# A change to a kernel

A Trainium2 kernel in Tile. Each change is traced through the code before it is run; then its result is given, and at the end why.

## The inputs

From the reference program:

~~~python
D_MODEL = 1024
BATCH = 1
SEQ = 1024
DEPTH = 1
N_MEM = 256
GM_GROUPS = 4
GM_DIM = 128
GM_CHUNK = 128
GM_WIDTH = GM_GROUPS * GM_DIM
DN_HEADS = 4
DN_DK = 128
DN_DV = 128
DN_CHUNK = 64
CONV_W = 4
DN_QK = DN_HEADS * DN_DK
DN_V = DN_HEADS * DN_DV
MIX_WIDTH = GM_WIDTH + DN_V
D_FF = 4 * D_MODEL
XA_HEADS = 4
XA_DIM = D_MODEL // XA_HEADS
EPS = 1e-6
IN_SIZES = (GM_WIDTH, GM_WIDTH, DN_QK, DN_QK, DN_V, DN_V, DN_HEADS, DN_HEADS)
D_IN = 2 * GM_WIDTH + 2 * DN_QK + 2 * DN_V + 2 * DN_HEADS
D_MIX = D_MODEL
W_POOL = D_MIX // 4
W_SCONV = D_MIX // 4
W_CONF = D_MIX // 4
W_ATTN = D_MIX // 4
POOL_WINDOWS = (2, 4, 8, 16)
N_POOL_GROUPS = len(POOL_WINDOWS)
POOL_GROUP = W_POOL // N_POOL_GROUPS
SCONV_K = 3
CONF_K = 31
N_HEADS = 4
HEAD_V = W_ATTN // N_HEADS
HEAD_QK = HEAD_V // 2
SPLIT_SIZES = (W_POOL, W_SCONV, W_SCONV, W_SCONV, W_CONF, W_CONF, W_ATTN, W_ATTN, W_ATTN)
D_IN_2 = sum(SPLIT_SIZES)
D_FF_2 = ((8 * D_MODEL + 3 * 256 - 1) // (3 * 256)) * 256
def setup_inputs(seed=0):
    out = dict(first_inputs(seed))
    for name, value in second_inputs(seed + 1).items():
        if name != "x":
            out[name + "_2"] = value
    return out
def setup_inputs(seed=0):
    import zlib
    import numpy as np
    out = dict(_drawn_inputs(seed))
    spreads = {}
    factors = {'gm_ln_g': 8.0,
     'gm_ln_b': 7.494,
     'gm_bs': 5.808,
     'dn_onorm': 5.759,
     'norm_xa': 8.0,
     'norm_mem': 8.0,
     'norm_ffn': 2.83,
     'conf_dw_b_2': 5.957,
     'conf_ln_g_2': 3.995,
     'conf_ln_b_2': 8.0,
     'q_norm_g_2': 8.0,
     'k_norm_g_2': 8.0,
     'lam_q1_2': 41.648,
     'lam_k1_2': 41.424,
     'lam_q2_2': 6.651,
     'lam_k2_2': 178.248,
     'subln_g_2': 3.502,
     'pool_scale_2': 2.856,
     'norm2_g_2': 3.102,
     'rel_bias_2': 2.68}
    for name, (base, spread) in spreads.items():
        noise = np.random.default_rng([zlib.crc32(name.encode()), seed]).standard_normal(out[name].shape)
        drawn = base * np.exp(spread * noise) if base else spread * noise
        out[name] = __import__('jax').numpy.asarray(drawn.astype(out[name].dtype))
    for name, factor in factors.items():
        out[name] = (out[name] * factor).astype(out[name].dtype)
    return out
~~~

## The kernel

This version passes the check below. Parts that the changes do not touch are left out, as marked.

~~~python
import math
from contextlib import ExitStack
import concourse.bass as bass
import concourse.tile as tile
from concourse import mybir
F32 = mybir.dt.float32
I32 = mybir.dt.int32
F32R = mybir.dt.float32r
BF16 = mybir.dt.bfloat16
AF = mybir.ActivationFunctionType
ALU = mybir.AluOpType
AX = mybir.AxisListType
S = 1024
D = 1024
KT = D // 128
NT = S // 128
NM = 256
EPS = 1e-6
# ... lines 19 to 28 left out
G_MIX, G_XA, G_MEM, G_FFN, G_FIN, G_N1, G_N2 = 0, 8, 16, 24, 32, 40, 48
G_CONV, G_ONORM, G_POOL, G_SC, G_CW, G_CB, G_CG, G_CBB, G_QG, G_KG = 56, 104, 105, 107, 113, 175, 177, 179, 181, 182
G_GG, G_GB, G_SUB = 183, 187, 191
G_N = 192
B_DT, B_AL, B_LAM = 0, 4, 8
B_N = 136
PRI = 200
QD = 2
MN = 1
YA = 2
FS = 9
FE = 16
FAR = 4
NL = 5
# ... lines 43 to 49 stand in the diff
class Event:
    def __init__(self):
        self.done = False
        self.aps = []
    def set(self, *aps):
        self.done = True
        self.aps = list(aps)
class Clock:
    LAT = {"tensor": 0.07, "vector": 0.13, "scalar": 0.13, "gpsimd": 0.1, "dma": 0.0}
    def __init__(self):
# ... lines 60 to 64 left out
        self.psum = set()
# ... lines 66 to 71 left out
    def opened(self, name, tag, bufs):
        ring = self.ring.setdefault(tag, [])
        if len(ring) >= bufs:
            old = ring[-bufs]
            self.read[name] = max(self.read.get(old, 0.0), self.seen(old, None))
        ring.append(name)
# ... lines 78 to 80 left out
    def note(self, eng, op, args, kw):
        aps = [a for a in list(args) + list(kw.values()) if isinstance(a, bass.AP)]
        if not aps:
            return
        outs = [aps[0]] + [kw[k] for k in ("accum_out",) if k in kw]
        ins = [a for a in aps[1:] if a is not kw.get("accum_out")]
        n = max(self.size(a) for a in aps[:2])
        start = max([self.seen(a.tensor.name, eng) for a in aps] + [self.read.get(a.tensor.name, 0.0) for a in outs])
        if op == "dma_start":
# ... lines 90 to 94 left out
            self.t["dma"] = max(self.t["dma"], start + 1.5) + self.size(aps[0]) * min(128, aps[0].shape[0]) * 4 / 360e3
            end = self.t["dma"] + 1.7
        else:
            e = eng
            if eng == "tensor":
                w, x = aps[1], aps[2]
# ... lines 101 to 111 left out
            if self.shared(eng, op, ins):
                begin = self.held(eng, begin)
                mine = self.port[eng]
                mine.append((begin, begin + dur))
# ... lines 116 to 136 left out
    def when(self, needs):
        r = 0.0
        for x in needs:
            if isinstance(x, tuple):
                tag, bufs, n = x
                ring = self.ring.get(tag, [])
                if len(ring) + n > bufs:
                    old = ring[n - bufs - 1]
                    r = max(r, self.read.get(old, 0.0), self.seen(old, None))
            elif isinstance(x, Event):
                if not x.done:
                    return None
                r = max(r, self.when(x.aps))
# ... lines 150 to 152 left out
class Eng:
# ... lines 154 to 157 left out
    def __getattr__(self, op):
        f = getattr(self._e, op)
        def call(*args, **kw):
            self._c.note(self._n, op, args, kw)
            ins = f(*args, **kw)
            if self._w:
                past = self._past
                past.append(ins.ins)
# ... lines 166 to 176 left out
class Kern:
    def __init__(self, ctx, tc, ins, outs):
# ... lines 179 to 182 left out
        pool = lambda n, b, **k: ctx.enter_context(tc.tile_pool(name=n, bufs=b, **k))
# ... lines 184 to 191 left out
        self.psm = self.psx.enter_context(tc.tile_pool(name="psm", bufs=8 - NB, space=bass.MemoryType.PSUM))
# ... lines 193 to 198 left out
        self.gv = self.pc.tile([128, G_N], F32, name="gv")
# ... lines 200 to 202 left out
        nc.scalar.activation(one, one, AF.Copy)
    def spawn(self, gen, prio=0):
        self.tasks.append([prio, len(self.tasks) + self.n, gen, []])
        self.n += 1
# ... lines 207 to 227 left out
    def u(self, p, dt=F32, shape=(128, 1024)):
        t = self.pu.tile(list(shape), dt, tag="u", name=self.nm(p))
        return t
# ... lines 231 to 235 left out
    def small(self, p, cols, dt=F32, tag=None, bufs=None):
        bufs = bufs or (4 if cols <= 8 else 2)
        return self.ps1.tile([128, cols], dt, tag=tag or f"{p}{cols}", name=self.nm(p), bufs=bufs)
# ... lines 239 to 242 left out
    def ring(self, t, tag, bufs):
        self.clock.opened(t.tensor.name, tag, bufs)
# ... lines 245 to 252 left out
    def store(self, dst, src, ev=None):
        yield [src]
        self.nc.sync.dma_start(dst, src)
        if ev:
            ev.set(src)
    def load_split(self, src, p, to, key, ev, need=()):
# ... lines 259 to 263 left out
        ev.set(*to[key])
    def plan(self):
        i = self.i
        p = []
        w = lambda a, kt=8: p.append((a, kt))
        m2 = lambda a: p.append((a.rearrange("p m k c -> p (m k) c"), 8))
# ... lines 270 to 277 left out
        self.wfar = set(range(len(p) + FS, len(p) + FE))
        self.wvec = set(range(len(p), len(p) + 16, 2)) | {0}
# ... lines 280 to 294 left out
        for name, j in ORDER2:
            for mt in tiles[name](j):
                w(i["w_in_2"][mt])
# ... lines 298 to 301 left out
        self.wstops.append(len(p))
        for q in range(11):
            for n in ("w_gate", "w_up"):
                self.pairs.append((i[n][2 * q], i[n][2 * q + 1]))
# ... lines 306 to 313 left out
        self.wstops.append(len(p))
        self.pat, self.pops = 0, {}
    def wload(self, j, part=None):
        if part:
            if j not in self.wraw:
                self.wraw[j] = self.pw.tile([128, 8, 128], F32, tag="raw", name=self.nm("wr"), bufs=2)
            self.nc.sync.dma_start(self.wraw[j][:, part], self.wplan[j][0][:, part])
            return
        if j < self.wstops[0] and j not in self.wraw:
            a, kt = self.wplan[j]
            if j in self.wfar:
                raw = self.u("wr").rearrange("p (k c) -> p k c", c=128)
            else:
                raw = self.pw.tile([128, kt, 128], F32, tag="raw", name=self.nm("wr"), bufs=2)
            self.wraw[j] = raw
            (self.nc.sync if j < 3 else self.nc.scalar).dma_start(raw, a)
    def wsplit(self, j, parts=None):
        if j < self.wstops[0] and (parts or j not in self.wready):
            raw, kt = self.wraw[j], self.wplan[j][1]
# ... lines 333 to 336 left out
            else:
                hi, lo = (self.pw.tile([128, kt, 128], F32R, tag=p, name=self.nm(p), bufs=2) for p in ("wh", "wl"))
            eng = self.nc.vector if j in self.wvec else self.nc.gpsimd
            for s in parts or [slice(0, kt)]:
                self.nc.scalar.activation(hi[:, s], raw[:, s], AF.Copy)
                eng.tensor_tensor(lo[:, s], raw[:, s], hi[:, s].bitcast(F32), ALU.subtract)
# ... lines 343 to 360 left out
    def split(self, src, hi, lo, gain=None):
        nc = self.nc
        if gain is None:
            nc.scalar.activation(hi, src, AF.Copy)
            nc.vector.tensor_tensor(lo, src, hi.bitcast(F32), ALU.subtract)
        else:
            nc.scalar.activation(hi, src, AF.Copy, scale=gain)
# ... lines 368 to 392 left out
    def pair_load(self, j, own=False):
        self.praw = [self.u("pr") if own else self.pw.tile([128, 1024], F32, tag="raw", name=self.nm("pr"), bufs=2) for _ in range(2)]
        for t, a in zip(self.praw, self.pairs[j]):
            self.nc.sync.dma_start(t, a.rearrange("p k c -> p (k c)"))
    def pair_prep(self, j, more, early=False):
        nc = self.nc
        ops = self.pops[j] = {}
        r0, r1 = self.praw
        self.praw = None
        half = lambda x, n: x[:, n * 512:n * 512 + 512]
        ring = lambda p: self.pw.tile([128, 8, 128], F32R, tag=p, name=self.nm(p), bufs=2).rearrange("p k c -> p (k c)")
        def put(src, names, own):
# ... lines 405 to 408 left out
            nc.scalar.activation(hi, src, AF.Copy)
# ... lines 410 to 415 left out
        nc.vector.tensor_tensor(half(sa, 0), half(r1, 0), half(r1, 1), ALU.add)
# ... lines 417 to 420 left out
        nc.vector.tensor_tensor(half(sb, 0), half(r0, 0), half(r1, 0), ALU.subtract)
# ... lines 422 to 427 left out
        nc.scalar.activation(half(t, 0), half(r1, 1), AF.Copy)
        nc.gpsimd.tensor_tensor(half(t, 1), half(r1, 1), half(t, 0).bitcast(F32), ALU.subtract)
        ops[4] = (half(t, 0), half(t, 1))
        del t, r0, r1
# ... lines 432 to 434 left out
    def pair(self, j, blk, more, c11, c12, c2, first=False, need=()):
# ... lines 436 to 442 left out
        def prod(n, ps, start):
            w = ops.pop(n)
            for k in range(4):
                yield [blk.ev[n][k], *w] + ([self.free_s()] if start and k == 0 else [])
# ... lines 447 to 454 left out
                if not more:
                    blk.X[n][k] = None
                    blk.ev[n][k].aps = []
# ... lines 458 to 466 left out
        with urgent():
            nc.scalar.activation(t[:, :512], a[0], AF.Copy)
# ... lines 469 to 519 left out
    def stream_on(self):
# ... lines 521 to 524 left out
        self.ev_last.set()
# ... lines 526 to 529 left out
        self.ev_room.set()
        yield
    class Blocks:
        def __init__(self, k, gcol, pool=()):
            self.k, self.gcol, self.pool = k, gcol, pool
            self.X = {n: [None] * 4 for n in range(1, 8)}
            self.ev = {n: [Event() for _ in range(4)] for n in range(1, 8)}
            self.n, self.done, self.acc = 0, 0, k.u("acc")
            self.g, self.ev_g = [None] * 8, [Event() for _ in range(8)]
            self.xd = k.dram("xd", [8, 128, 1024])
            self.ev_xd = [Event() for _ in range(8)]
            self.rb = Event()
            self.col = self.row = None
        def put(self, name, i, hi, lo):
            self.X[name][i] = (hi, lo)
            self.ev[name][i].set(hi, lo)
        def add(self, x):
# ... lines 547 to 549 left out
            k.spawn(k.store(self.xd[n], x, self.ev_xd[n]), 2)
        def build(self, n, x):
# ... lines 552 to 554 left out
            nc.scalar.activation(g, x, AF.Copy, scale=k.gv[:, self.gcol + n:self.gcol + n + 1])
            if n % 2 == 0:
                t = k.u("b1", F32R)
                nc.scalar.activation(half(t, 0), half(g, 0), AF.Copy)
                self.g[n] = g
                self.ev_g[n].set(g)
# ... lines 561 to 564 left out
            else:
                h, l = k.u("b2h", F32R), k.u("b2l", F32R)
                nc.scalar.activation(h, g, AF.Copy)
# ... lines 568 to 573 left out
                self.ev_g[n - 1].aps = []
# ... lines 575 to 578 left out
                nc.scalar.activation(h, ta, AF.Copy)
# ... lines 580 to 588 left out
                nc.scalar.activation(h, tb, AF.Copy)
# ... lines 590 to 595 left out
            if self.done:
                yield [self.acc]
            k.sumsq(self.acc, x, self.done == 0, eng=nc.gpsimd if n in self.pool else None)
# ... lines 599 to 601 left out
        def rows(self):
            k = self.k
            yield [self.acc]
            self.col = yield from k.rms_col(self.acc, D)
            self.row = k.u("rb")
            yield from k.tok_bcast(self.col, self.row)
# ... lines 608 to 614 left out
        self.hs, self.got, self.xs = {}, [Event() for _ in range(32)], [None] * 8
# ... lines 616 to 633 left out
    def hidden_down(self, sizes, hd, ev, done):
        at = [sum(sizes[:c]) for c in range(len(sizes))]
        hs, xs = self.hs, self.xs
# ... lines 637 to 651 left out
        self.xs = None
    def down(self, kt, hs, xs, done=None, there=()):
        nc = self.nc
        m = 8 // kt
        for q in range(8 // m):
            wh, wl = self.wnext()
            for j in range(m):
                mt = q * m + j
# ... lines 660 to 664 left out
    def rsqrt(self, v, cols):
        nc = self.nc
        y = self.small("ry", cols)
        q = self.small("rq", cols)
        p = self.small("rp", cols)
        yield [v]
        nc.vector.tensor_scalar(y.bitcast(I32), v.bitcast(I32), -0.5, 1597463007.0, ALU.mult, ALU.add)
        for _ in range(2):
            yield [y]
            nc.vector.tensor_tensor(q, y, y, ALU.mult)
            yield [q]
            nc.vector.tensor_tensor(q, q, v, ALU.mult)
            yield [q]
            nc.vector.tensor_scalar(p, q, 0.375, -1.25, ALU.mult, ALU.add)
            yield [p]
            nc.vector.tensor_tensor(p, p, q, ALU.mult)
            yield [p]
            nc.vector.scalar_tensor_tensor(y, p, 1.875, y, ALU.add, ALU.mult)
        yield [y]
        return y
    def colsum(self, acc, nt=NT):
        ps = self.s("cs")
# ... lines 687 to 693 left out
        ps = self.s(p)
# ... lines 695 to 697 left out
    def tok_bcast(self, col, out, nt=NT):
        nc = self.nc
        for h in range(0, nt, 4):
            yield [col]
            n = min(4, nt - h)
            ps = self.s("tb")
            for t in range(n):
                nc.tensor.transpose(ps[:, t * 128:t * 128 + 128], col[:, h + t:h + t + 1].broadcast_to([128, 128]), self.ident)
            nc.scalar.activation(out[:, h * 128:(h + n) * 128], ps[:, :n * 128], AF.Copy)
    def tokensum(self, acc, p):
        v = self.small(p, 8)
        for half in range(2):
            yield [acc, self.free_s()]
            pt = self.transpose4(acc, half, "cs")
            self.nc.vector.tensor_reduce(v[:, half * 4:half * 4 + 4], pt.rearrange("p (t d) -> p t d", d=128), AX.X, ALU.add)
        return v
    def rms_col(self, acc, d, nt=NT):
        nc = self.nc
        if nt == NT:
            v = yield from self.tokensum(acc, "v")
            nc.vector.tensor_scalar(v, v, 1.0 / d, EPS, ALU.mult, ALU.add)
        else:
            ps = self.colsum(acc, nt)
            v = self.small("v", nt)
            nc.vector.tensor_scalar(v, ps[:, :nt], 1.0 / d, EPS, ALU.mult, ALU.add)
        return (yield from self.rsqrt(v, nt))
    def sumsq(self, acc, x, first, gain=None, eng=None):
# ... lines 725 to 733 left out
        ps = self.s(p)
# ... lines 735 to 768 left out
    def memory_norm(self):
# ... lines 770 to 772 left out
        acc = self.u("macc")
# ... lines 774 to 920 left out
    def post_qkv(self, h, part, xc, nrm):
        nc, gv = self.nc, self.gv
# ... lines 923 to 929 left out
        nc.scalar.activation(y, xc, AF.Copy, scale=gv[:, cw + 3:cw + 4])
# ... lines 931 to 997 left out
        if part == 0:
            self.QT[h], self.E[h] = self.E[h], None
            self.ev_q[h].set(self.QT[h])
        else:
            self.AT[h] = AT
            self.ev_k[h].set(AT)
    def delta(self):
# ... lines 1005 to 1020 left out
        tz = self.small("tz", 256, tag="vn256", bufs=3)
        for j in range(31):
            n, m = j + 1, 31 - j
            tv = tz[:, :n * m].rearrange("p (c i) -> p c i", i=m)
            nc.vector.tensor_tensor(tv, Zv[:, 0:n, j:j + 1].broadcast_to([128, n, m]),
                                    Lv[:, j:j + 1, j + 1:32].broadcast_to([128, n, m]), ALU.mult)
# ... lines 1027 to 1044 left out
        for hp in range(2):
# ... lines 1046 to 1053 left out
            nc.scalar.activation(P_[:, hp * 512:hp * 512 + 512], pP, AF.Copy)
        for hp in range(2):
# ... lines 1056 to 1063 left out
            for j in range(2):
                for c2 in range(2):
# ... lines 1066 to 1069 left out
                    else:
                        nc.scalar.activation(dst, src, AF.Copy, scale=-1.0)
        del DN, P_
        c64 = lambda x: x.rearrange("p (c i) -> p c i", i=64)
        for hp in range(2):
            XP = self.u("XP")
            for step in range(3):
                for j in range(2):
# ... lines 1078 to 1090 left out
                    if step == 0:
                        nc.scalar.activation(lo, ps[0:64], AF.Copy)
                    elif step == 1:
                        nc.scalar.activation(up, ps[64:128], AF.Copy)
# ... lines 1095 to 1101 left out
    def scan(self, hp, XT):
# ... lines 1103 to 1107 left out
        for t in range(NT):
# ... lines 1109 to 1119 left out
            if t:
                pa = self.s("pa")
                rt = self.small("rr", 256, bufs=4)
# ... lines 1123 to 1133 left out
            vn = self.small("vn", 256, bufs=3)
            nc.vector.tensor_tensor(d2(vn), d2(pb[:, 256:512]),
                                    self.bf2.rearrange("p (h t) -> p h t", t=8)[:, 2 * hp:2 * hp + 2, t:t + 1].broadcast_to([128, 2, 128]), ALU.mult)
            yield [vn]
            if t < NT - 1:
                for j, h, o, o2 in J:
                    nc.tensor.matmul(pb[:, o], vk[:, o2], vn[:, o], start=True, stop=True)
                sn = self.small("st", 256, tag="state", bufs=4)
# ... lines 1142 to 1148 left out
            if t:
                for j, h, o, o2 in J:
                    nc.scalar.activation(ot[:, o], pa[:, o2], AF.Copy, scale=self.edec[:, h * 8 + t:h * 8 + t + 1])
# ... lines 1152 to 1155 left out
            else:
                nc.scalar.activation(ot, pb[:, 256:512], AF.Copy)
# ... lines 1158 to 1163 left out
    def post_o(self, hp, half, o):
        nc, gv = self.nc, self.gv
# ... lines 1166 to 1170 left out
        ss = self.small("oss", 8)
# ... lines 1172 to 1174 left out
        nc.vector.tensor_scalar(ss, ss, 1.0 / 128, EPS, ALU.mult, ALU.add)
        rs = yield from self.rsqrt(ss, 8)
        nc.vector.tensor_tensor(t2(rs), t2(rs), fq, ALU.mult)
        nc.vector.tensor_tensor(r8(o), r8(o), rs.unsqueeze(2).broadcast_to([128, 8, 128]), ALU.mult)
# ... lines 1179 to 1181 left out
        for j in range(2):
# ... lines 1183 to 1187 left out
            nc.vector.scalar_tensor_tensor(g, ps, gv[:, G_ONORM:G_ONORM + 1], g, ALU.mult, ALU.mult)
# ... lines 1189 to 1191 left out
            if half == 1:
                self.ev_yb[h].set(sg)
    def gating(self, gr, nrm):
# ... lines 1195 to 1201 left out
        done = Event()
# ... lines 1203 to 1210 left out
    def gating_ln(self, gr, t, vt, done):
        nc = self.nc
        r8 = lambda x: x.rearrange("p (t d) -> p t d", d=128)
        b8 = lambda c, n=8: c.unsqueeze(2).broadcast_to([128, n, 128])
        mu, vs = self.small("mu", 8), self.small("vs", 8)
# ... lines 1216 to 1226 left out
        nc.vector.tensor_scalar(vs, vs, 1.0 / 128, EPS, ALU.mult, ALU.add)
        rs = yield from self.rsqrt(vs, 8)
        nc.vector.tensor_tensor(r8(vt), r8(vt), b8(rs), ALU.mult)
        done.set(vt)
    def gating_mix(self, gr, vt, uu, ya, done):
        nc = self.nc
        r4 = lambda x: x.rearrange("p (t d) -> p t d", d=128)
        bs = self.wsT[:, 512 + gr * 128:512 + gr * 128 + 128].unsqueeze(1).broadcast_to([128, 4, 128])
        for half in range(2):
# ... lines 1236 to 1241 left out
            nc.vector.scalar_tensor_tensor(r4(ya[:, sl]), r4(pm), self.gv[:, G_GG + gr:G_GG + gr + 1], bs, ALU.mult, ALU.add)
# ... lines 1243 to 1245 left out
        self.ev_ya[gr].set(ya)
    def mixer(self):
        nc, i = self.nc, self.i
        evs = lambda n: [Event() for _ in range(n)]
        self.ev_dec, self.ev_mem = Event(), Event()
        self.ev_kv = evs(4)
        self.ev_k, self.ev_q, self.ev_v, self.ev_yb, self.ev_ya, self.ev_E = (evs(4) for _ in range(6))
        nrm = self.Norm(self, G_MIX)
        nc.sync.dma_start(self.gv, i["gvec"])
        x = []
        for k in range(8):
            x.append(self.u("x"))
# ... lines 1258 to 1271 left out
        ps = [[self.b("gm"), self.b("gm")], [self.s("gm"), self.s("gm")]]
# ... lines 1273 to 1303 left out
        for q in range(2):
            for h in range(2):
                nc.scalar.activation(xcs[q][:, h * 512:h * 512 + 512], ps[q][h], AF.Copy)
# ... lines 1307 to 1315 left out
        for h in range(4):
            if h < 2:
                xc, xcs[h] = xcs[h], None
            else:
                xc = self.u("xc")
                def evac(sl, ps):
                    nc.scalar.activation(xc[:, sl], ps, AF.Copy)
# ... lines 1323 to 1339 left out
        ya, xs, ev = {}, [], evs(4)
        for gr in range(4):
            self.spawn(self.load_split(self.yad[gr], "ya", ya, gr, ev[gr], [self.ev_ya[gr]] + ([self.ev_kv[YA]] if YA >= 0 else [])), 2)
        yield from self.memory_kv()
        yield ev
        for k in range(8):
            x = self.u("x1")
            nc.sync.dma_start(x, i["xT"][k])
            xs.append(x)
        del x
        self.yb, ev = {}, evs(4)
        for h in range(H1):
            self.spawn(self.load_split(self.ybd[h], "yb", self.yb, h, ev[h], [self.ev_yb[h]]), 2)
        yield from self.down(4, ya, xs)
        del ya
        yield ev
        return xs
    def gate(self, h, nrm):
# ... lines 1358 to 1363 left out
        self.spawn(self.store(self.sgd[h], t), 2)
# ... lines 1365 to 1371 left out
    def gating_weights(self):
# ... lines 1373 to 1379 left out
        ps = self.s("wsum")
        nc.tensor.matmul(ps, self.ones, self.wsT[:, :512], start=True, stop=True)
        for gr in range(4):
            sl = slice(512 + gr * 128, 640 + gr * 128)
            nc.vector.scalar_tensor_tensor(self.wsT[:, sl], ps[:, gr * 128:gr * 128 + 128], self.gv[:, G_GB + gr:G_GB + gr + 1], self.wsT[:, sl], ALU.mult, ALU.add)
# ... lines 1385 to 1387 left out
    def xhead(self, h, qs, os_, ev):
# ... lines 1389 to 1399 left out
        def scores(t2):
            p = self.u("xp")
            ps = self.s("xs")
            mx, sm = self.small("mx", 2), self.small("sm", 2)
# ... lines 1404 to 1411 left out
            for j in range(2):
                o = slice(j * 256, j * 256 + 256)
                nc.scalar.activation(p[:, o], ps[:, o], AF.Exp, scale=sc, bias=mx[:, j:j + 1], accum_out=sm[:, j:j + 1])
            rs = self.small("rs2", 2)
# ... lines 1416 to 1440 left out
        for dt in range(2):
# ... lines 1442 to 1454 left out
            ev[2 * h + dt].set(hi, lo)
    def cross(self, xs):
# ... lines 1457 to 1459 left out
        ev_xd = [Event() for _ in range(8)]
        yb = self.yb
        def done(mt):
            nrm.add(xs[mt])
            self.spawn(self.store(xd[mt], xs[mt], ev_xd[mt]), 2)
            xs[mt] = None
        yield from self.down(4, yb, xs, done)
# ... lines 1467 to 1469 left out
        ev = [Event() for _ in range(8)]
        for mt in range(8):
# ... lines 1472 to 1475 left out
            qs.append(q)
            if mt % 2:
                h = mt // 2
                self.spawn(self.xhead(h, qs[mt - 1:mt + 1], os_, ev), 1)
        del nrm, qs, q
        nxt = self.Blocks(self, G_FFN)
        for mt in range(8):
            if mt == 6:
                first = self.pairs_begin(16)
                next(first)
            x = self.u("x2")
            yield [ev_xd[mt]]
            nc.sync.dma_start(x, xd[mt])
# ... lines 1489 to 1492 left out
            for h in range(2):
                sl = slice(h * n, h * n + n)
                ps = self.b("gm")
                for k in range(8):
                    yield [ev[k]]
# ... lines 1498 to 1508 left out
    def mlp(self, nrm, done):
        nc = self.nc
        hd = self.dram("hd", [32, 128, 1024])
        ev = [Event() for _ in range(32)]
        put = self.kept(hd, ev)
# ... lines 1514 to 1520 left out
        for q in range(16):
# ... lines 1522 to 1534 left out
            def r11(ps):
                nc.scalar.activation(t[:, :512], ps, AF.Copy)
# ... lines 1537 to 1542 left out
                put(2 * q, t)
            self.pat += 1
        del t
        self.psx.close()
        self.open_pairs()
        self.spawn(self.biases(), 5)
        yield from self.hidden_down([4] * 8, hd, ev, done)
    def open_pairs(self):
        self.nps = 2
# ... lines 1552 to 1585 stand in the diff
        rbt = self.small("rbt", 4, tag="rbt", bufs=1)
        nc.sync.dma_start(rbt[0:32], self.i["relb"])
        oh = self.u("oh")
        nc.sync.dma_start(oh[0:32, 0:384], self.i["oneh"])
        nc.sync.dma_start(oh[0:4, 512:896], self.i["ohm"])
        yield [rbt, oh]
        pb = self.s("pb")
        nc.tensor.matmul(pb[0:4, 0:384], rbt[0:32], oh[0:32, 0:384], start=True, stop=True)
        nc.vector.tensor_copy(bb[0:4, 0:384], pb[0:4, 0:384])
# ... lines 1595 to 1603 left out
    def head_bias(self, h, to, ev):
        nc = self.nc
        tf = self.small("tf", 256, tag="vn256", bufs=3)
# ... lines 1607 to 1611 left out
        to += [self.small(p, 256, F32R, tag="state" if h < 2 else "rr256", bufs=4) for p in ("bh", "bl")]
        self.split(pbt[:, :256], *to)
        ev.set(*to)
    def lam(self):
        nc, bv = self.nc, self.bv
        lt = self.small("lt", 64, tag="w64")
        ls = self.small("ls", 2, tag="ls", bufs=1)
# ... lines 1619 to 1622 left out
        self.nlam = self.small("nlam", 1, tag="nlam", bufs=1)
        nc.vector.tensor_tensor(self.nlam, ls[:, 1:2], ls[:, 0:1], ALU.subtract)
        nc.vector.tensor_scalar(self.nlam, self.nlam, LAM_INIT, None, ALU.subtract)
    def second(self, xs, out):
        nc = self.nc
        cst, gv, bv = self.cst, self.gv, self.bv
        evs = lambda n: [Event() for _ in range(n)]
        self.ev_qk, self.ev_vT, self.ev_cu, self.ev_o = evs(2), evs(4), evs(2), Event()
        hs = self.h2
        rb = lambda: self.rb2
        self.idr = self.pc.tile([128, 128], F32R, name="idr")
        nc.scalar.activation(self.idr, self.ident, AF.Copy)
        self.lam()
        self.poolw = self.small("wp", 256, tag="vn256", bufs=3)
        for j in range(2):
            nc.sync.dma_start(self.poolw[:, j * 128:j * 128 + 128], self.i["poolw"][j])
        extra = [self.ev_rb2]
        def zt(p, into=None, raw=False):
            t = self.u(p)
            def evac(sl, ps):
                if raw:
                    nc.scalar.activation(t[:, sl], ps, AF.Copy)
                else:
                    nc.vector.tensor_tensor(t[:, sl], ps, (into or self.rb2)[:, sl], ALU.mult)
            yield from self.big(hs, evac, () if raw else extra)
            return t
# ... lines 1649 to 1652 left out
        self.ao, self.ya2 = [None, None], None
        self.ev_at, self.ev_y = evs(5), evs(7)
        self.ev_at[0].set()
        self.cu = [None, None]
        self.spawn(self.conf_out(), 3)
        first = {"pool": 0, "sconv": 2}
        at = {first[name] + j: n for n, (name, j) in enumerate(ORDER2) if name in first}
        late = max(n for n, (name, j) in enumerate(ORDER2) if name == "conf") + CL
        at[4] = at[5] = late
# ... lines 1662 to 1677 stand in the diff
                    self.spawn(self.attention(2 * j + hh), 2)
                del t
            elif name == "conf":
                a = yield from zt("ca")
                g_ = yield from zt("cg")
                self.spawn(self.conf_in(j, a, g_), 3)
                del a, g_
            elif name == "sconv":
                c = yield from zt("sc")
                sh = yield from zt("sh", c)
                b = yield from zt("sb")
                self.spawn(self.sconv(j, sh, b), 3)
                del c, sh, b
            else:
                z = yield from zt("zp")
# ... lines 1693 to 1699 stand in the diff
            xh, xl = ys[k]
            nc.tensor.matmul(ps, w[0][:, k], xh[:, sl], start=(n == 0), stop=False)
            nc.tensor.matmul(ps, w[0][:, k], xl[:, sl], start=False, stop=False)
            nc.tensor.matmul(ps, w[1][:, k], xh[:, sl], start=False, stop=(n == 5))
        def added(x, ps, h):
            sl = slice(h * 512, h * 512 + 512)
            with self.tc.high_priority(PRI):
                nc.vector.tensor_tensor(x[:, sl], ps, x[:, sl], ALU.add)
        first = self.pairs_begin(38, True)
        for mt in range(8):
            if mt > 4:
# ... lines 1711 to 1735 stand in the diff
                ps = self.b("gm")
# ... lines 1737 to 1743 stand in the diff
        ya, ys, self.ya2 = [ys[6], self.ya2], None, None
        nrm = self.Blocks(self, G_N2, NP)
        def added_all(mt):
            nrm.add(xs[mt])
            xs[mt] = None
            if mt < 2 or mt == 5:
                next(first)
        yield from self.down(2, ya, xs, added_all)
# ... lines 1752 to 1755 left out
        self.psm = self.psx.enter_context(self.tc.tile_pool(name="psm3", bufs=6, space=bass.MemoryType.PSUM))
# ... lines 1757 to 1759 left out
        ev = [Event() for _ in range(22)]
        put = self.kept(hd, ev)
        lo, al = slice(0, 512), slice(0, 1024)
        self.hidden_first(hd, nrm)
        gated = Event()
        def late(g):
# ... lines 1766 to 1770 left out
            gated.set()
        for q in range(11):
# ... lines 1773 to 1788 left out
            def r11(ps):
                nc.scalar.activation(g[0][:, lo], ps, AF.Copy)
# ... lines 1791 to 1812 left out
        yield from self.hidden_down([4, 4, 4, 4, 4, 2], hd, ev, lambda mt, xs: nc.sync.dma_start(out[mt], xs[mt]))
        self.psx.close()
    def attn_v(self, j, t):
        nc = self.nc
        v = self.u("vkeys")
        for half in range(2):
            yield [t, self.free_s()]
            pt = self.transpose4(t, half, "zvT")
            nc.scalar.activation(v.rearrange("p (h k d) -> p k h d", h=2, d=64)[:, half * 4:half * 4 + 4], pt.rearrange("p (k h d) -> p k h d", h=2, d=64), AF.Copy)
# ... lines 1822 to 1833 stand in the diff
        v = self.small("zv2", 32)
        for half in range(2):
# ... lines 1836 to 1845 stand in the diff
            ps = yield from self.bcast4(rs[:, hf * 16:hf * 16 + 16], "zb", 4)
            sl = slice(hf * 512, hf * 512 + 512)
            nc.vector.scalar_tensor_tensor(t[:, sl], t[:, sl], gv[:, gcol:gcol + 1], ps, ALU.mult, ALU.mult)
        for x, half in enumerate(self.split_new(t, "zqk")):
            yield [half]
            nc.sync.dma_start(self.qkd[j, a, x], half.bitcast(F32))
        self.nqk[j] += 1
        if self.nqk[j] == 2:
            self.ev_qk[j].set()
    def attention(self, h):
# ... lines 1856 to 1871 left out
        done = [Event() for _ in range(NT)]
        for qt in range(NT):
# ... lines 1874 to 1876 left out
            mx, sm = self.small("amx", 2), self.small("asm", 2)
            P = []
            for m in range(2):
# ... lines 1880 to 1902 left out
                P.append(p)
# ... lines 1904 to 1906 left out
            if qt == 5:
                self.ev_at[h + 1].set()
# ... lines 1909 to 1915 left out
        ss = self.small("ass", 8)
        nc.vector.tensor_reduce(ss, q3, AX.X, ALU.add)
        nc.vector.tensor_scalar(ss, ss, 1.0 / 64, EPS, ALU.mult, ALU.add)
        rs = yield from self.rsqrt(ss, 8)
        nc.vector.tensor_scalar(rs, rs, 1.0 - LAM_INIT, None, ALU.mult)
        nc.vector.tensor_tensor(ao, ao, rs.unsqueeze(2).broadcast_to([128, 8, 64]), ALU.mult)
        self.nao[j] += 1
        self.heads += 1
        if self.nao[j] == 2:
            y = self.u("yat")
            for half in range(2):
                yield [self.ao[j]]
                pt = self.transpose4(self.ao[j], half, "yaT")
                nc.scalar.activation(y[:, half * 512:half * 512 + 512], pt, AF.Copy, scale=self.gv[:, G_SUB:G_SUB + 1])
# ... lines 1930 to 1932 left out
            else:
                self.ya2 = self.split_new(y, "y")
                self.ev_o.set(*self.ya2)
    def attn_value(self, ao, vT, qt, P, sm, done):
        nc = self.nc
        n = (qt + 1) * 128
        rs = self.small("ars", 4)
# ... lines 1940 to 1947 left out
        for c0 in range(0, n, 512):
# ... lines 1949 to 1956 left out
            nc.scalar.activation(aT[:, c0:c1], pt[:, :c1 - c0], AF.Copy)
# ... lines 1958 to 1962 left out
        nc.scalar.activation(ao[:, qt], po[:, 0:64], AF.Copy, scale=rs[:, 0:1])
        done.set(ao)
    def y_keep(self, k, src):
        yield [src]
        self.ys[k] = self.split_new(src, "y")
        self.ev_ys[k].set(*self.ys[k])
    def y_set(self, k, src):
# ... lines 1970 to 1972 left out
        self.spawn(self.store(self.yd[k], src, self.ev_y[k]), 2)
    def sconv(self, j, sh, b):
        nc, gv = self.nc, self.gv
        nc.gpsimd.tensor_tensor(sh, sh, self.rb2, ALU.mult)
# ... lines 1977 to 1979 left out
        nc.scalar.activation(y, sh, AF.Copy, scale=gv[:, w + 2:w + 3])
        for d in (1, 2):
            nc.vector.scalar_tensor_tensor(y[:, d:], sh[:, :1024 - d], gv[:, w + 2 - d:w + 3 - d], y[:, d:], ALU.mult, ALU.add)
# ... lines 1983 to 1985 left out
    def poolmix(self, j, z):
        nc, cst, gv = self.nc, self.cst, self.gv
# ... lines 1988 to 2007 left out
        for hf in range(2):
# ... lines 2009 to 2011 left out
            nc.scalar.activation(y[:, sl], ps, AF.Copy, scale=gv[:, G_POOL + j:G_POOL + j + 1])
        self.y_set(j, y)
    def conf_in(self, j, a, g_):
        nc, gv = self.nc, self.gv
        apart = lambda x: x.rearrange("p (n h) -> p h n", h=2)
        w = G_CW + 31 * j
        hs = self.small("hs", 16)
        pairs = gv[:, w + 1:w + 31].rearrange("p (m o) -> p m o", o=2)
        nc.vector.tensor_tensor(hs[:, 1:16], pairs[:, :, 0], pairs[:, :, 1], ALU.add)
        nc.vector.tensor_copy(hs[:, 0:1], gv[:, w:w + 1])
# ... lines 2022 to 2028 left out
        tap = lambda d: gv[:, w + 30 - d:w + 31 - d]
        parts = [(y2[:, :512], a0, lambda k: tap(2 * k), 16), (y2[:, 512:], a1, lambda k: tap(2 * k + 1), 15), (sc[:, 512:], both, lambda k: hs[:, 15 - k:16 - k], 16)]
        for y, x, t, n in parts:
            nc.scalar.activation(y, x, AF.Copy, scale=t(0))
# ... lines 2033 to 2039 left out
        bias = gv[:, G_CB + j:G_CB + j + 1]
# ... lines 2041 to 2046 left out
        self.ev_cu[j].set(y)
    def conf_out(self):
        nc, gv = self.nc, self.gv
# ... lines 2050 to 2065 left out
        rs = yield from self.rms_col(cs, 256)
        rb = self.u("crb")
        yield from self.tok_bcast(rs, rb)
        for j in range(2):
            nc.vector.tensor_tensor(cu[j], cu[j], rb, ALU.mult)
            nc.scalar.activation(cu[j], cu[j], AF.Silu, scale=gv[:, G_CG + j:G_CG + j + 1], bias=gv[:, G_CBB + j:G_CBB + j + 1])
            self.y_set(4 + j, cu[j])
        self.cu = None
    def main(self):
        self.plan()
        xs = yield from self.mixer()
# ... lines 2077 to 2083 stand in the diff
        def done(k, xs):
            if k == 0:
                self.acc, self.acf = self.u("acc"), self.u("acf")
# ... lines 2087 to 2094 stand in the diff
        yield from self.second(None, self.o["out"])
    def run(self):
        self.spawn(self.main(), 10)
        self.drive()
def host_arrays(inp):
    import numpy as np
    f = np.float32
    A = {k: np.asarray(v) for k, v in inp.items()}
# ... lines 2103 to 2105 left out
    def mt(w):
        k, m = w.shape
        return np.ascontiguousarray(w.reshape(k // 128, 128, m // 128, 128).transpose(2, 1, 0, 3))
    def pr(w):
        return np.ascontiguousarray(mt(w)[:, :, [0, 2, 4, 6, 1, 3, 5, 7]])
# ... lines 2111 to 2116 left out
    def rep(v):
        return np.broadcast_to(v.reshape(1, -1), (128, v.size))
# ... lines 2119 to 2147 left out
    o["w_in"] = mt(z("w_in")[:, :3072])
# ... lines 2149 to 2152 left out
    o["xa_wq"] = mt(z("xa_wq"))
    o["xa_wo"] = mt(z("xa_wo"))
    o["ffn_w1"] = pr(z("ffn_w1"))
    o["ffn_w2"] = dn(z("ffn_w2"), 4)
    o["w_in_2"] = mt(z("w_in_2"))
    o["w_out_2a"] = mt(z("w_out_2")[:768])
# ... lines 2159 to 2173 left out
    o["ohm"] = np.broadcast_to(np.where(dist >= 0, f(3e38), f(NEG))[None], (4, 384))
    return {k: np.ascontiguousarray(v, dtype=f) for k, v in o.items()}
def kernel(**inputs):
# ... lines 2177 to 2190 left out
    return np.ascontiguousarray(got.reshape(D, S).T.reshape(1, S, D))
~~~

## The check

Each version is built for the chip and then run in the instruction-level simulator with its race detector on. The run must end, and the outputs must be finite and agree with the reference within bounds. A version can fail by a data race, a semaphore race, a deadlock, NaN or inf, wrong values, a read of memory that it has not written, or a refusal by the build. The simulator fills memory that was never written with NaN and refuses most reads of bytes that still belong to an earlier tile. Tile gives a tile its slot at its first write; tiles of one tag take their slots in the order in which the code first writes them, while other ready work may be reordered; a deadlock over slots is found when the kernel is built.

## Change 1, to the kernel above

~~~diff
--- before.py
+++ after.py
@@ -43,7 +43,6 @@
 ND = 2
 CL = 2.5
 NP = (1, 2, 3, 4, 5)
-RZ = 1
 W2 = 6
 ORDER1 = ["k", "gating", "gate", "q", "v"]
 ORDER2 = [("attn", 0), ("conf", 0), ("sconv", 1), ("conf", 1), ("sconv", 0), ("attn", 1), ("pool", 1), ("pool", 0)]
@@ -1552,34 +1551,35 @@
         self.psx = ExitStack()
         self.psm = self.psx.enter_context(self.tc.tile_pool(name="psm2", bufs=2, space=bass.MemoryType.PSUM))
         self.psd = self.psx.enter_context(self.tc.tile_pool(name="psd", bufs=2, space=bass.MemoryType.PSUM))
-    def first_norms(self, xs):
+    def first_norms(self):
         nc, gv = self.nc, self.gv
         yield [self.acc, self.acf]
+        v = yield from self.tokensum(self.acc, "v")
         pf = yield from self.tokensum(self.acf, "vf")
-        rf = yield from self.rms_col(self.acc, D)
-        v2 = self.small("v2", 8)
-        nc.vector.tensor_tensor(v2, rf, rf, ALU.mult)
-        nc.vector.tensor_tensor(v2, v2, pf[:, :8], ALU.mult)
-        nc.vector.tensor_scalar(v2, v2, 1.0 / D, EPS, ALU.mult, ALU.add)
-        r1 = yield from self.rsqrt(v2, 8)
-        r1f = self.small("r1f", 8)
-        nc.vector.tensor_tensor(r1f, r1, rf, ALU.mult)
+        self.rf = self.small("rf", 8, tag="rf", bufs=1)
+        self.v2 = self.small("v2", 8, tag="v2", bufs=1)
+        nc.vector.tensor_scalar(v, v, 1.0 / D, EPS, ALU.mult, ALU.add)
+        nc.vector.tensor_scalar(pf, pf, 1.0 / D, None, ALU.mult)
+        nc.vector.scalar_tensor_tensor(self.v2, v, EPS, pf, ALU.mult, ALU.add)
+        self.ev_v2.set(self.v2)
+        r1f = yield from self.rsqrt(self.v2, 8)
         self.rb2 = self.u("r1b")
         yield from self.tok_bcast(r1f, self.rb2)
         self.ev_rb2.set(self.rb2)
-        rfb = self.u("rfb")
-        yield from self.tok_bcast(rf, rfb)
+        rf = yield from self.rsqrt(v, 8)
+        nc.vector.tensor_copy(self.rf, rf)
         self.acc = self.acf = None
-        self.spawn(self.final_out(xs, rfb), 4)
-    def final_out(self, xs, rfb):
-        nc = self.nc
-        for k in range(8):
-            yield [rfb]
-            nc.scalar.activation(xs[k], xs[k], AF.Copy, scale=self.gv[:, G_FIN + k:G_FIN + k + 1])
-            nc.gpsimd.tensor_tensor(xs[k], xs[k], rfb, ALU.mult)
-            yield [xs[k]]
-            nc.sync.dma_start(self.xd2[k], xs[k])
-            xs[k] = None
+    def residual(self, k, ev):
+        x = self.u("x4")
+        self.nc.sync.dma_start(x, self.xd2[k])
+        yield [x, self.ev_rfb]
+        self.nc.vector.scalar_tensor_tensor(x, x, self.gv[:, G_FIN + k:G_FIN + k + 1], self.rfb, ALU.mult, ALU.mult)
+        self.x4[k] = x
+        ev.set(x)
+    def final_row(self):
+        self.rfb = self.u("rfb")
+        yield from self.tok_bcast(self.rf, self.rfb)
+        self.ev_rfb.set(self.rfb)
     def bias_tiles(self):
         nc, cst = self.nc, self.cst
         bb = self.u("bb")
@@ -1662,16 +1662,18 @@
         self.yorder = sorted(range(6), key=lambda k: at[k])
         self.ydirect = [k for k in self.yorder if len(ORDER2) - ND <= at[k] < len(ORDER2) and k < 4]
         self.ys, self.ev_ys, self.heads = {}, evs(6), 0
+        self.ev_rfb, self.x4, ev4 = Event(), [None] * 8, evs(8)
         for n, (name, j) in enumerate(ORDER2):
+            if n == len(ORDER2) - 1:
+                self.spawn(self.final_row(), 4)
             if n == NL:
                 for k in self.yorder:
                     if k not in self.ydirect:
                         self.spawn(self.load_split(self.yd[k], "y", self.ys, k, self.ev_ys[k], [self.ev_y[k]]), 5)
             if name == "attn":
                 for a in range(2):
-                    raw = 2 * j + a < RZ
-                    t = yield from zt("zqk", raw=raw)
-                    self.spawn(self.attn_qk(j, a, t, raw), 1)
+                    t = yield from zt("zqk", raw=True)
+                    self.spawn(self.attn_qk(j, a, t), 1)
                 t = yield from zt("zv")
                 self.spawn(self.attn_v(j, t), 1)
                 for hh in range(2):
@@ -1693,7 +1695,9 @@
                 self.spawn(self.poolmix(j, z), 3)
                 del z
         self.h2 = hs = None
-        xs = []
+        xs = self.x4
+        for mt in range(2):
+            self.spawn(self.residual(mt, ev4[mt]), 4)
         ys, ev, ev6 = self.ys, self.ev_ys, Event()
         def part(ps, w, h, n, k):
             sl = slice(h * 512, h * 512 + 512)
@@ -1711,25 +1715,23 @@
                 next(first)
             if mt == 1 and ahead:
                 self.wnext()
-                xs.append(x2)
+                self.spawn(self.residual(mt + 2, ev4[mt + 2]), 4)
                 continue
-            x = self.u("x4")
-            nc.sync.dma_start(x, self.xd2[mt])
-            xs.append(x)
+            if mt + 2 < 8:
+                self.spawn(self.residual(mt + 2, ev4[mt + 2]), 4)
             w = self.wnext()
             ahead = mt == 0 and self.heads == 4
             if ahead:
                 w2 = self.wready[self.wat]
-                x2 = self.u("x4")
-                nc.sync.dma_start(x2, self.xd2[1])
                 d = self.s2("gm")
                 ps = [self.b("gm"), self.b("gm"), d[:, 0:512], d[:, 512:1024]]
                 for n, k in enumerate(self.yorder):
                     yield [ev[k]]
                     for q in range(4):
                         part(ps[q], w2 if q > 1 else w, q % 2, n, k)
+                yield ev4[:2]
                 for q in range(4):
-                    added(x2 if q > 1 else x, ps[q], q % 2)
+                    added(xs[q // 2], ps[q], q % 2)
                 del d, ps, w2
                 continue
             for h in range(2):
@@ -1737,7 +1739,12 @@
                 for n, k in enumerate(self.yorder):
                     yield [ev[k]]
                     part(ps, w, h, n, k)
-                added(x, ps, h)
+                yield [ev4[mt]]
+                added(xs[mt], ps, h)
+        for e in ev4:
+            e.aps = []
+        self.rfb = self.x4 = None
+        self.ev_rfb.aps = []
         ys.clear()
         self.spawn(self.load_split(self.yd[6], "y", ys, 6, ev6, [self.ev_y[6]]), 5)
         yield [ev6, self.ev_o]
@@ -1822,12 +1829,9 @@
         self.vkeys[j] = v
         for hh in range(2):
             self.ev_vT[2 * j + hh].set(v)
-    def attn_qk(self, j, a, t, raw):
+    def attn_qk(self, j, a, t):
         nc, gv, cst = self.nc, self.gv, self.cst
-        if raw:
-            yield [t, self.ev_rb2]
-            nc.vector.tensor_tensor(t, t, self.rb2, ALU.mult)
-            yield [t]
+        yield [t]
         sq = self.u("zsq")
         nc.scalar.activation(sq, t, AF.Square)
         yield [sq, self.free_s()]
@@ -1836,10 +1840,11 @@
             yield [self.free_s()]
             pt = self.transpose4(sq, half, "zn")
             nc.vector.tensor_reduce(v[:, half * 16:half * 16 + 16], pt.rearrange("p (c d) -> p c d", d=32), AX.X, ALU.add)
-        if a == 0:
-            nc.vector.tensor_scalar(v, v, 32 * EPS, None, ALU.add)
-        else:
-            nc.vector.tensor_scalar(v, v, 1.0 / 32, EPS, ALU.mult, ALU.add)
+        yield [v, self.ev_v2]
+        w = v.rearrange("p (t g) -> p t g", g=4)
+        nc.vector.scalar_tensor_tensor(w, self.v2.unsqueeze(2).broadcast_to([128, 8, 4]), 32 * EPS, w, ALU.mult, ALU.add)
+        if a:
+            nc.vector.tensor_scalar(v, v, 1.0 / 32, None, ALU.mult)
         rs = yield from self.rsqrt(v, 32)
         gcol = G_QG if a == 0 else G_KG
         for hf in range(2):
@@ -2077,7 +2082,7 @@
         nrm = yield from self.cross(xs)
         self.h2 = []
         self.xd2 = self.dram("xd2", [8, 128, 1024])
-        self.ev_rb2 = Event()
+        self.ev_rb2, self.ev_v2 = Event(), Event()
         nc, gv = self.nc, self.gv
         gg = self.small("gg", 8, tag="gg", bufs=1)
         nc.vector.tensor_tensor(gg, gv[:, G_FIN:G_FIN + 8], gv[:, G_N1:G_N1 + 8], ALU.mult)
@@ -2087,8 +2092,10 @@
             self.h2.append(self.split_new(xs[k], "h", gg[:, k:k + 1]))
             self.sumsq(self.acc, xs[k], k == 0)
             self.sumsq(self.acf, xs[k], k == 0, gv[:, G_FIN + k:G_FIN + k + 1])
+            self.spawn(self.store(self.xd2[k], xs[k]), 2)
+            xs[k] = None
             if k == 7:
-                self.spawn(self.first_norms(xs), 0)
+                self.spawn(self.first_norms(), 0)
         self.bias, self.ev_b = [[] for _ in range(4)], [Event() for _ in range(4)]
         yield from self.mlp(nrm, done)
         del nrm
~~~

### Trace

1. Diff, hunk by hunk.
- Constants: `RZ` goes.
- `first_norms`: it loses `xs`, computes v2 without rf, and creates `self.rf` and `self.v2` (tags "rf" and "v2", one buffer, [128,8]). It sets `ev_v2`, and no longer makes rfb. `final_out` goes.
- New `residual(k, ev)`: one "u" tile, a load from `xd2[k]`, and a vector op with `rfb`. New `final_row`: one "u" tile plus `tok_bcast` banks.
- `second`, first part: `ev_rfb`, `x4` and `ev4`; `final_row` is spawned at n = 7; every zqk tile is raw.
- `second`, output loop: residuals run two tiles ahead, `added` waits for `ev4`, and references are cleared afterwards.
- `attn_qk`: no rb2 multiply; eps is scaled by v2.
- `main`: `ev_v2` is created, `xd2[k]` is stored raw at once, and `xs[k] = None`.

2. Does the new v2 mean the same? Let m = mean x² + EPS, and F = mean (g x)². The old chain gives rf = m^-1/2, v2 = F/m + EPS and r1f = rf·v2^-1/2, which is 1/sqrt(F + EPS·m). The new lines are `v*1/D + EPS` (m), `pf*1/D` (F), and `scalar_tensor_tensor(self.v2, v, EPS, pf, mult, add)` (EPS·m + F). `r1f = rsqrt(self.v2)` is the same number. The rsqrt body writes only y, q and p, so v survives for the second call, `rsqrt(v, 8)`.

3. Does q/k normalisation stay right without rb2? With z raw and q = z/sqrt(v2), the old q side is q/sqrt(sum q² + 32 EPS). That equals z/sqrt(sum z² + 32 EPS·v2). The new op computes v2·(32 EPS) + w, in that operand order. For a = 1 the whole sum is then divided by 32, giving sum/32 + EPS·v2. Both agree algebraically.

4. Layout of `w`: half 0 reduces `p (c d)` with d=32 over 512 columns, so c runs 0..15 as 4 tokens blocks × 4 groups, and half 1 writes 16..31. Index = t·4 + g. The view `(t g)` with g=4 is [128,8,4]. v2 column t comes from `tokensum`, whose column half*4 + t is the same token block. First (0,0) uses v2[0]; index 17 uses t=4, g=1; last 31 uses t=7, g=3. The broadcast matches.

5. Operand rules. In `attn_qk` both tensor inputs are fp32 SBUF starting at partition 0. The residual op reads x and rfb from SBUF, also at partition 0, with a [128,1] gain from gv. No PSUM double read and no differing start quadrants arise. The in-place output has the same element order as its input, so the partial-overlap hazard of the Trainium skill's VectorE page does not arise.

6. Who writes v2 before `attn_qk` reads it? `yield [v, self.ev_v2]` is reached first, and the event is set only after the write to `self.v2`. `self.v2` is dereferenced after that yield. `ev_v2` is made in `main` before the mlp, so the name exists. Its tag has one buffer and one tile, so nothing recycles it.

7. Is `self.rf` written before `final_row` reads it? `final_row` does not wait on an event; `tok_bcast` yields only `[col]`. Its producer is `first_norms`, priority 0, spawned at k = 7 of the mlp. Non-raw zt projections wait on `ev_rb2`, set before the second rsqrt, so at least the object and its start are guaranteed. After that only the short rsqrt chain remains, while seven ORDER2 entries of matmuls pass before n = 7. The driver's selection lines are omitted, but a prio-0 chain of about a dozen small ops lagging that far is implausible. Hardware dependencies then follow from Tile.

8. `xd2`: old code stored scaled values; new code stores raw x, and the residual computes x·g_fin·rfb, the same product. Is the load traced after the store? The store is spawned at priority 2 during the mlp's down phase and waits only for its source; the earliest load is after all ORDER2. Setting `xs[k] = None` leaves the generator's own reference to the source, and split_new and both `sumsq` calls precede it. Nothing later uses xs: `second(None, ...)` rebinds it to `self.x4`.

9. Residual coverage. Before the loop: 0 and 1. Non-ahead: mt 0→2, 1→3, 5→7, and 6 and 7 spawn none. Ahead: mt=0 spawns 2; mt=1 enters the `continue` branch and spawns 3; mt=2 spawns 4. Every index appears once. In the ahead path `yield ev4[:2]` precedes `xs[q // 2]`: q 0,1 use x4[0], q 2,3 use x4[1]. In the ordinary path `yield [ev4[mt]]` precedes `added(xs[mt], ...)`. No None is dereferenced.

10. Could the wait form a circle? `main` waits on ev4, which waits on ev_rfb, which needs `final_row`. That was spawned at n = 7, needs rf, one u tile and "tb" banks through `s`. The loop's banks are from `b`, and from `s2` in the ahead case; the printed pools are psm2 (2) and psd (2). Whether `b` shares with `s` is in lines left out. The ahead case takes two `b` banks plus `s2` before its wait, but yields on `ev[k]` in between, where `final_row` at priority 4 gets its turn; it is also traced earlier, during the last projection. Its evacuations depend on no later bank.

11. "u" slots. Removed: rfb and the eight xs kept through the start of `second`. Added: rfb from n = 7, while h2 is still held, and two x4 tiles ahead in the loop. At mt = 5 all eight x4 tiles may exist, with rfb, and own-pair tiles start after mt > 4. The old loop reached eight only at mt = 7. h2's pairs are released before the loop. The pool size and the attention holdings are omitted, so no total can be formed; a slot deadlock is the open risk.

12. Release of references. ev4's aps are emptied, `self.rfb` and `self.x4` are dropped, `ev_rfb.aps` is cleared, and `xs` keeps the list until `added_all` clears each entry. Each residual generator ends after `ev.set`. No leaked tile shows.

13. Small tags: v8 now lives through two rsqrt calls, with four buffers, and only tokensum/rms_col use it. zv2 has two buffers and may wait on ev_v2. That event needs psum and small slots of other tags; the first-norms task does not use zv2. The ring ry32 is also not used by it. No cycle.

14. Weighing. Algebra, layout, coverage and event order all close. The riskiest new access is the residual's read of `self.rfb`, closed by `yield [x, self.ev_rfb]`; the next is `self.v2`, closed by `yield [v, self.ev_v2]`. What remains is u occupancy with rfb and two prefetched x4 tiles, which would show as a deadlock at build. The forecast is a pass, with deadlock as the main alternative.

Verdict before the run: it passes the check (chance of passing: 70 in 100).

### Result

The version was refused by the build.

~~~text
AssertionError: In a pool, same tags must have the same bufs, align_bytes and offset, but bufs 1 != 4 or align_bytes 32 != 32 or offset None != None for v2
  line 2105, in run: self.drive()
  line 221, in drive: best[3] = next(best[2]) or []
  line 1560, in first_norms: self.v2 = self.small("v2", 8, tag="v2", bufs=1)
  line 237, in small: return self.ps1.tile([128, cols], dt, tag=tag or f"{p}{cols}", name=self.nm(p), bufs=bufs)
~~~

## Trying a fix

The message says that tag "v2" is requested with bufs 1 while the pool already holds it with bufs 4. The bufs 1 comes from the new line `self.v2 = self.small("v2", 8, tag="v2", bufs=1)`. The other number comes from default naming: `small` forms `f"{p}{cols}"` and takes 4 buffers for at most 8 columns. In `rms_col`, `self.small("v", nt)` with nt = 2 gives exactly "v2". That is likely the memory norm, since NM is 256, or two token blocks, and it runs before `first_norms`. The old `self.small("v2", 8)` had the default tag "v28" and did not collide. The repair needs a single-buffer tag that no prefix plus column count can form. Borrowing four recycled buffers would endanger the long-lived v2. The tag "rf" has no such digit ending.

~~~diff
--- before.py
+++ after.py
@@ -1558,5 +1558,5 @@
         pf = yield from self.tokensum(self.acf, "vf")
         self.rf = self.small("rf", 8, tag="rf", bufs=1)
-        self.v2 = self.small("v2", 8, tag="v2", bufs=1)
+        self.v2 = self.small("v2", 8, tag="v2keep", bufs=1)
         nc.vector.tensor_scalar(v, v, 1.0 / D, EPS, ALU.mult, ALU.add)
         nc.vector.tensor_scalar(pf, pf, 1.0 / D, None, ALU.mult)
~~~

The tag "v2keep" ends in a letter, so no default tag equals it, and v2 keeps its own single slot for every call of `attn_qk`. Space should not grow: the old default tags "v28" and "r1f8" of four buffers each are gone, against two single buffers. The build stopped before `final_row` and the output loop of `second`, so the "u" occupancy with rfb and prefetched x4 tiles is still untested; a slot deadlock there is the main risk. Chance of passing: 70 in 100.

The patched version passed the check.

The run confirms that the new tag ends the conflict and that no slot deadlock follows; the patched version was not run on a chip. The patch cures the fault for the check, gives up nothing of the change and adds no order. "Borrowing four recycled buffers would endanger" v2 is not borne out: without an explicit tag it would get `v28`, where the printed lines place no other tile. So, as far as those lines show, the repair did not need a single-buffer tag either. The caller with two columns is a guess at left-out lines.

## Why change 1 failed

Within one pool, tiles of one tag must have the same `bufs`, `align_bytes` and `offset`; the rule comes from the message, and here `bufs` differed: the new line asked for 1 under tag `v2`, which the pool already held with 4. An explicit tag takes part in it exactly as a generated one does.

Before the change, `v2 = self.small("v2", 8)` took its tag from the helper. The column count was appended to the prefix, which gave `v28`, a tag that no other printed line forms, and the helper gave it the default of four buffers for at most 8 columns.

On a chip. The build refuses this version, so no program exists and nothing reaches a chip.

The trace in hindsight. Step 6 went wrong: "Its tag has one buffer and one tile, so nothing recycles it." It took the explicit string `v2` as unique and never compared it with the tags that `small` builds. Step 1 had listed the tag, and step 13 worked with `v8`, `zv2` and `ry32`, yet neither formed the tag for `self.small("v", nt)` at `nt` 2. `NM = 256` and the branch of `rms_col` for `nt` other than `NT` pointed to a two-column caller. Step 14 then went wrong in naming the `u` occupancy as all that remained.

The open risk of step 11, a deadlock over `u` slots, did not show in the patched version, which has the same `u` tiles. The order left unconfirmed in step 7, `self.rf` written before `final_row`, is likewise unchanged in the patched version, which passed.

To carry over. When a change gives a pool tile an explicit tag and `bufs`, list the other explicit tags in that pool and every default tag that the allocating helper forms there, with the actual column counts, and compare `bufs`, `align_bytes` and `offset` wherever the strings coincide.
